# A change to a kernel

A Trainium2 kernel in Tile. Each change is traced through the code before it is run; then its result is given, and at the end why.

## The inputs

From the reference program:

~~~python
D_MODEL = 1024
BATCH = 1
SEQ = 1024
DEPTH = 2
N_MIXERS = 2
CONV_EXPAND = 2
CONV_WIDTH = D_MODEL * CONV_EXPAND
CONV_K = 3
HEAD_DIM = 64
HEADS_PER_GROUP = D_MODEL // HEAD_DIM
DILATED_GROUPS = ((128, 1), (512, 4), (2048, 16))
N_GROUPS = len(DILATED_GROUPS)
ATTN_WIDTH = HEADS_PER_GROUP * HEAD_DIM
QKV_COLS = N_GROUPS * 3 * ATTN_WIDTH
BLOCK = 128
N_BUCKETS = 32
MAX_DISTANCE = 2048
EPS = 1e-6
N_CONV_LAYERS = (DEPTH + 1) // 2
N_ATTN_LAYERS = DEPTH // 2
kernel_name = "hybrid_shortconv_dilated_attn_trunk"
_drawn_inputs = setup_inputs
def setup_inputs(seed: int = 0) -> dict:
    key = jax.random.key(seed)
    ks = jax.random.split(key, 12)
    f32 = jnp.float32
    nc, na = N_CONV_LAYERS, N_ATTN_LAYERS
    x = jax.random.normal(ks[0], (BATCH, SEQ, D_MODEL), f32)
    conv_norm = 1.0 + 0.1 * jax.random.normal(ks[1], (nc, D_MODEL), f32)
    conv_w_in = jax.random.normal(ks[2], (nc, D_MODEL, 4 * CONV_WIDTH), f32) * D_MODEL ** -0.5
    conv_w = jax.random.normal(ks[3], (nc, CONV_K, CONV_WIDTH), f32) * CONV_K ** -0.5
    conv_w_out = jax.random.normal(ks[4], (nc, CONV_WIDTH, D_MODEL), f32) * CONV_WIDTH ** -0.5
    attn_norm = 1.0 + 0.1 * jax.random.normal(ks[5], (na, D_MODEL), f32)
    attn_w_in = jax.random.normal(ks[6], (na, D_MODEL, QKV_COLS + ATTN_WIDTH), f32) * D_MODEL ** -0.5
    attn_q_gain = 1.0 + 0.1 * jax.random.normal(ks[7], (na, N_GROUPS, HEAD_DIM), f32)
    attn_k_gain = 1.0 + 0.1 * jax.random.normal(ks[8], (na, N_GROUPS, HEAD_DIM), f32)
    attn_w_out = jax.random.normal(ks[9], (na, ATTN_WIDTH, D_MODEL), f32) * ATTN_WIDTH ** -0.5
    rel_bias = 0.5 * jax.random.normal(ks[10], (N_BUCKETS, N_GROUPS * HEADS_PER_GROUP), f32)
    return {"x": x, "conv_norm": conv_norm, "conv_w_in": conv_w_in, "conv_w": conv_w,
            "conv_w_out": conv_w_out, "attn_norm": attn_norm, "attn_w_in": attn_w_in,
            "attn_q_gain": attn_q_gain, "attn_k_gain": attn_k_gain, "attn_w_out": attn_w_out,
            "rel_bias": rel_bias}
def setup_inputs(seed=0):
    import zlib
    import numpy as np
    out = dict(_drawn_inputs(seed))
    spreads = {}
    factors = {'attn_norm': 4.017, 'attn_q_gain': 8.0, 'attn_k_gain': 8.0}
    for name, (base, spread) in spreads.items():
        noise = np.random.default_rng([zlib.crc32(name.encode()), seed]).standard_normal(out[name].shape)
        drawn = base * np.exp(spread * noise) if base else spread * noise
        out[name] = __import__('jax').numpy.asarray(drawn.astype(out[name].dtype))
    for name, factor in factors.items():
        out[name] = (out[name] * factor).astype(out[name].dtype)
    return out
~~~

## The kernel

This version passes the check below.

~~~python
import math
from contextlib import ExitStack
import numpy as np
import concourse.bass as bass
import concourse.tile as tile
from concourse import mybir
from concourse._compat import with_exitstack
F32 = mybir.dt.float32
F32R = mybir.dt.float32r
I32 = mybir.dt.int32
AF = mybir.ActivationFunctionType
OP = mybir.AluOpType
AX = mybir.AxisListType
PSUM = bass.MemoryType.PSUM
DRAM = bass.MemoryType.DRAM
P = 128
D = 1024
S = 1024
KT = D // P
HALF = 512
E = 2048
NE = E // P
H = 16
HP = H // 2
G = 3
EPS = 1e-6
NEG = -1.0e30
@with_exitstack
def trunk(ctx: ExitStack, tc: tile.TileContext, a, out):
    nc = tc.nc
    consts = ctx.enter_context(tc.tile_pool(name="consts", bufs=1))
    dram = ctx.enter_context(tc.tile_pool(name="dram", bufs=1, space=DRAM))
    bigp = ctx.enter_context(tc.tile_pool(name="bigp", bufs=1))
    wp = ctx.enter_context(tc.tile_pool(name="wp", bufs=4))
    def const(name, shape):
        t = consts.tile(shape, F32, name=name)
        nc.gpsimd.dma_start(t, a[name])
        return t
    def load_w(src, n=1024):
        lo = wp.tile([P, 1024], F32R, name="wlo", tag="wlo", bufs=3)[:, :n]
        hi = wp.tile([P, 1024], F32R, name="whi", tag="whi", bufs=3)[:, :n]
        raw = wp.tile([P, 1024], F32, name="wraw", tag="wraw", bufs=2)[:, :n]
        nc.sync.dma_start(raw, src)
        nc.scalar.activation(hi, raw, AF.Copy)
        nc.vector.tensor_tensor(lo, raw, hi.bitcast(F32), op=OP.subtract)
        return hi, lo
    def rsqrt(pool, src, n, name, y=None):
        if y is None:
            y = pool.tile([P, n], F32, name=name, tag=name)
        t = pool.tile([P, n], F32, name=name + "t", tag=name + "t")
        nc.vector.tensor_scalar(y.bitcast(I32), src.bitcast(I32), -0.5, 1597463007.0, op0=OP.mult, op1=OP.add)
        for _ in range(3):
            nc.vector.tensor_tensor(t, y, y, op=OP.mult)
            nc.vector.scalar_tensor_tensor(t, t, -0.5, src, op0=OP.mult, op1=OP.mult)
            nc.vector.scalar_tensor_tensor(y, t, 1.5, y, op0=OP.add, op1=OP.mult)
        return y
    g1 = const("conv_norm", [P, KT])
    ident = const("ident", [P, P])
    ones = consts.tile([P, 1], F32, name="ones")
    nc.gpsimd.memset(ones, 1.0)
    ms2 = consts.tile([P, 24], F32, name="ms2")
    sqacc = consts.tile([P, S], F32, name="sqacc")
    def mean_square(pool, acc, ps, n, view):
        for j in range(n):
            nc.tensor.matmul(ps[:, j:j + 1], view(acc, j), ones, start=True, stop=True)
    bigs = ExitStack()
    big = bigs.enter_context(tc.tile_pool(name="big", bufs=1))
    h = big.tile([P, KT, 2, S], F32R, name="h", tag="big")
    y32 = bigp.tile([P, NE, S], F32, name="y32", tag="big")
    x1d = dram.tile([KT, P, S], F32, name="x1d")
    vecd = dram.tile([G, H, 512], F32, name="vecd")
    sk0 = dram.tile([H, P * 385], F32, name="sk0")
    sk1 = dram.tile([H, P * 385], F32, name="sk1")
    sk2 = dram.tile([H, P * 257], F32, name="sk2")
    szd = dram.tile([HP, P, S], F32, name="szd")
    yd = dram.tile([HP, P, S], F32, name="yd")
    od = dram.tile([HP, S, 2, 132], F32, name="od")
    with tc.tile_pool(name="rp", bufs=1) as rp, tc.tile_pool(name="cps", bufs=7, space=PSUM) as cps, \
            tc.tile_pool(name="cst", bufs=1, space=PSUM) as cst:
        R = rp.tile([P, S], F32, name="R")
        R2 = rp.tile([P, S], F32, name="R2")
        def load_x(hf):
            cs = slice(hf * HALF, hf * HALF + HALF)
            for kt in range(KT):
                xt = y32[:, 8 + kt, cs]
                nc.sync.dma_start(xt, a["x"][hf, kt])
                hi, lo = h[:, kt, 0, cs], h[:, kt, 1, cs]
                nc.scalar.activation(hi, xt, AF.Copy, scale=g1[:, kt:kt + 1])
                nc.vector.scalar_tensor_tensor(lo, xt, g1[:, kt:kt + 1], hi.bitcast(F32), op0=OP.mult,
                                               op1=OP.subtract)
                if kt == 0:
                    nc.scalar.activation(sqacc[:, cs], xt, AF.Square)
                else:
                    sq = cp.tile([P, HALF], F32, name="sq", tag="us")
                    nc.scalar.activation(sq, xt, AF.Square)
                    nc.gpsimd.tensor_tensor(sqacc[:, cs], sqacc[:, cs], sq, op=OP.add)
        def row_stats(hf):
            cs = slice(hf * HALF, hf * HALF + HALF)
            ps = cst.tile([P, HALF], F32, name="st", tag="st")
            mean_square(cp, sqacc, ps, 4, lambda t, j: t[:, hf * HALF + j * P:hf * HALF + (j + 1) * P])
            ms = cp.tile([P, 4], F32, name="ms", tag="ms")
            nc.vector.tensor_scalar(ms, ps[:, :4], 1.0 / D, EPS, op0=OP.mult, op1=OP.add)
            rt = rsqrt(cp, ms, 4, "rt")
            pb = cst.tile([P, HALF], F32, name="st", tag="st")
            for j in range(4):
                nc.tensor.transpose(pb[:, j * P:(j + 1) * P], rt[:, j:j + 1].to_broadcast([P, P]), ident)
            nc.scalar.activation(R[:, cs], pb, AF.Copy)
            nc.scalar.activation(R2[:, cs], R[:, cs], AF.Square)
        cw = const("conv_w", [P, NE, 3])
        g2 = const("attn_norm", [P, KT])
        def tables(vp, v):
            if v == 0:
                nc.gpsimd.dma_start(rel[:32], a["rel_bias"])
                nc.gpsimd.memset(rel[32:33], NEG)
            oh = vp.tile([33, 512], F32, name="oh", tag="oh", bufs=1)
            nc.gpsimd.dma_start(oh, a["onehot"][v])
            pv = cst.tile([P, HALF], F32, name="st", tag="st")
            nc.tensor.matmul(pv[:H], rel[:, v * H:(v + 1) * H], oh, start=True, stop=True)
            vs = vp.tile([H, 512], F32, name="vs", tag="vs", bufs=1)
            nc.scalar.activation(vs, pv[:H], AF.Copy)
            nc.gpsimd.dma_start(vecd[v], vs)
        def skew(v, h0):
            sk, w = ((sk0, 384), (sk1, 384), (sk2, 256))[v]
            nc.gpsimd.dma_start(sk[h0:h0 + 4].rearrange("h (i m) -> i h m", m=w + 1)[:, :, :w],
                                vecd[v, h0:h0 + 4][None, :, :w].to_broadcast([P, 4, w]))
        with tc.tile_pool(name="cp", bufs=2) as cp:
            rel = cp.tile([33, G * H], F32, name="rel", tag="rel", bufs=1)
            for e in range(NE):
                if e == 1:
                    for v in range(G):
                        tables(cp, v)
                elif 2 <= e < 14:
                    skew((e - 2) // 4, 4 * ((e - 2) % 4))
                vb = cp.tile([P, 2 + S], F32, name="vb", tag="vb")
                nc.gpsimd.memset(vb[:, 0:2], 0.0)
                us, sz, pB = {}, {}, {}
                W = {}
                def unit(k, hf):
                    evac(k, hf, products(k, hf))
                def products(k, hf):
                    cs = slice(hf * HALF, hf * HALF + HALF)
                    if k not in W:
                        W[k] = load_w(a["conv_w_in"][e, k])
                    whi, wlo = W[k]
                    ps = cps.tile([P, HALF], F32, name="pp", tag="pp")
                    for kt in range(KT):
                        ws = slice(kt * P, kt * P + P)
                        nc.tensor.matmul(ps, whi[:, ws], h[:, kt, 0, cs], start=(kt == 0), stop=False)
                        nc.tensor.matmul(ps, whi[:, ws], h[:, kt, 1, cs], start=False, stop=False)
                        nc.tensor.matmul(ps, wlo[:, ws], h[:, kt, 0, cs], start=False, stop=(kt == KT - 1))
                    return ps
                def evac(k, hf, ps):
                    cs = slice(hf * HALF, hf * HALF + HALF)
                    if k == 0:
                        us[hf] = cp.tile([P, HALF], F32, name="us", tag="us")
                        nc.vector.tensor_tensor(us[hf], ps, R2[:, cs], op=OP.mult)
                    elif k == 1:
                        nc.vector.tensor_tensor(vb[:, 2 + hf * HALF:2 + hf * HALF + HALF], ps, us[hf], op=OP.mult)
                    elif k == 2:
                        zs = cp.tile([P, HALF], F32, name="zs", tag="zs")
                        nc.vector.tensor_tensor(zs, ps, R[:, cs], op=OP.mult)
                        sz[hf] = cp.tile([P, HALF], F32, name="sz", tag="sz")
                        nc.scalar.activation(sz[hf], zs, AF.Silu)
                        nc.gpsimd.tensor_tensor(sz[hf], sz[hf], R[:, cs], op=OP.mult)
                    else:
                        t = cp.tile([P, HALF], F32, name="t", tag="t")
                        o = hf * HALF
                        nc.scalar.activation(t, vb[:, o:o + HALF], AF.Copy, scale=cw[:, e, 0:1])
                        nc.vector.scalar_tensor_tensor(t, vb[:, o + 1:o + 1 + HALF], cw[:, e, 1:2], t, op0=OP.mult,
                                                       op1=OP.add)
                        nc.vector.scalar_tensor_tensor(t, vb[:, o + 2:o + 2 + HALF], cw[:, e, 2:3], t, op0=OP.mult,
                                                       op1=OP.add)
                        nc.vector.tensor_tensor(t, ps, t, op=OP.mult)
                        nc.gpsimd.tensor_tensor(y32[:, e, cs], t, sz[hf], op=OP.mult)
                if e == 0:
                    for hf in range(2):
                        load_x(hf)
                        ps = {k: products(k, hf) for k in range(3)}
                        row_stats(hf)
                        for k in range(3):
                            evac(k, hf, ps[k])
                    unit(3, 0)
                    unit(3, 1)
                else:
                    for k in range(4):
                        for hf in range(2):
                            unit(k, hf)
    yhl = big.tile([P, NE, 2, HALF], F32R, name="yhl", tag="big")
    with tc.tile_pool(name="ops", bufs=7, space=PSUM) as ops, tc.tile_pool(name="op", bufs=3) as op, \
            tc.tile_pool(name="x1p", bufs=10) as x1p:
        x1t = {}
        h1 = None
        def split(hf):
            cs = slice(hf * HALF, hf * HALF + HALF)
            for kt in range(NE):
                hi, lo = yhl[:, kt, 0], yhl[:, kt, 1]
                nc.scalar.activation(hi, y32[:, kt, cs], AF.Copy)
                nc.vector.tensor_tensor(lo, y32[:, kt, cs], hi.bitcast(F32), op=OP.subtract)
        def make_h1(hf, dt):
            cs = slice(hf * HALF, hf * HALF + HALF)
            hi, lo = h1[:, dt, 0, cs], h1[:, dt, 1, cs]
            nc.scalar.activation(hi, x1t[hf, dt], AF.Copy, scale=g2[:, dt:dt + 1])
            nc.vector.scalar_tensor_tensor(lo, x1t[hf, dt], g2[:, dt:dt + 1], hi.bitcast(F32), op0=OP.mult,
                                           op1=OP.subtract)
        for hf in range(2):
            cs = slice(hf * HALF, hf * HALF + HALF)
            split(hf)
            if hf == 1:
                h1 = bigp.tile([P, KT, 2, S], F32R, name="h1", tag="big")
                for dt in range(KT):
                    make_h1(0, dt)
            for dt in range(KT):
                xt = op.tile([P, HALF], F32, name="xr", tag="xr")
                nc.gpsimd.dma_start(xt, a["x"][hf, dt])
                ps = ops.tile([P, HALF], F32, name="pp", tag="pp")
                for c in range(2):
                    whi, wlo = load_w(a["conv_w_out"][dt, c])
                    for k8 in range(8):
                        kt = c * 8 + k8
                        ws = slice(k8 * P, k8 * P + P)
                        nc.tensor.matmul(ps, whi[:, ws], yhl[:, kt, 0], start=(kt == 0), stop=False)
                        nc.tensor.matmul(ps, whi[:, ws], yhl[:, kt, 1], start=False, stop=False)
                        nc.tensor.matmul(ps, wlo[:, ws], yhl[:, kt, 0], start=False, stop=(kt == NE - 1))
                x1 = x1p.tile([P, HALF], F32, name="x1", tag="x1")
                x1t[hf, dt] = x1
                nc.vector.tensor_tensor(x1, ps, xt, op=OP.add)
                nc.gpsimd.dma_start(x1d[dt, :, cs], x1)
                if dt == 0:
                    nc.scalar.activation(sqacc[:, cs], x1, AF.Square)
                else:
                    sq = op.tile([P, HALF], F32, name="sq", tag="sq", bufs=2)
                    nc.scalar.activation(sq, x1, AF.Square)
                    nc.gpsimd.tensor_tensor(sqacc[:, cs], sqacc[:, cs], sq, op=OP.add)
                if hf == 1:
                    make_h1(1, dt)
    bigs.close()
    swap = const("swap", [P, P])
    gain = const("gain", [P, G, 2])
    nc.vector.tensor_scalar(gain[:, :, 0:1], gain[:, :, 0:1], 0.125, None, op0=OP.mult)
    rtok = consts.tile([P, 24], F32, name="rtok")
    er2 = consts.tile([P, 32], F32, name="er2")
    with tc.tile_pool(name="pp", bufs=3, space=PSUM) as pp, tc.tile_pool(name="sp", bufs=2, space=PSUM) as sp, \
            tc.tile_pool(name="ptp", bufs=1, space=PSUM) as ptp, tc.tile_pool(name="opp", bufs=2, space=PSUM) as opp, \
            tc.tile_pool(name="ap", bufs=2) as ap, tc.tile_pool(name="sm", bufs=2) as sm, \
            tc.manual_schedule(engines={mybir.EngineType.PE}):
        def temp(shape):
            t = ap.tile(shape, F32, name="tmp", tag="tmp", bufs=4)
            return t
        def raw_tile():
            t = ap.tile([P, HALF], F32, name="raw", tag="raw", bufs=4)
            return t
        def qk_tile(dt):
            t = ap.tile([P, S], dt, name="qk", tag="qk", bufs=10)
            return t
        R1 = sqacc
        def stats():
            ps = pp.tile([P, HALF], F32, name="pp", tag="pp")
            for g in range(G):
                mean_square(sm, sqacc, ps[:, 8 * g:], 8, lambda t, j: blk(t, g, j))
            nc.vector.tensor_scalar(ms2, ps[:, :24], 1.0 / D, EPS, op0=OP.mult, op1=OP.add)
            rsqrt(sm, ms2, 24, "rt", rtok)
        def spread():
            for hf in range(2):
                pb = pp.tile([P, HALF], F32, name="pp", tag="pp")
                for j in range(4):
                    b = hf * 4 + j
                    nc.tensor.transpose(pb[:, j * P:(j + 1) * P], rtok[:, b:b + 1].to_broadcast([P, P]), ident)
                nc.scalar.activation(R1[:, hf * HALF:(hf + 1) * HALF], pb, AF.Copy)
                pb2 = pp.tile([P, HALF], F32, name="pp", tag="pp")
                for j in range(4):
                    b = hf * 4 + j
                    nc.tensor.transpose(pb2[:, j * P:(j + 1) * P], ms2[:, b:b + 1].to_broadcast([P, P]), ident)
                mt = temp([P, HALF])
                nc.vector.transpose(mt.rearrange("p (c q) -> p c q", q=32), pb2.rearrange("p (c q) -> p c q", q=32))
                nc.vector.tensor_scalar(er2[:, hf * 16:(hf + 1) * 16],
                                        mt.rearrange("p (c q) -> p c q", q=32)[:, :, 0], EPS, None, op0=OP.mult)
        def blk(t, g, b):
            if g == 0:
                return t[:, b * P:(b + 1) * P]
            if g == 1:
                return t.rearrange("p (n s c) -> p c n s", n=2, c=4)[:, b // 2, b % 2]
            return t.rearrange("p (i r) -> p r i", r=8)[:, b]
        items = []
        marks = {}
        def item(load=None):
            it = {"load": load, "thunks": [], "w": None}
            items.append(it)
            return it
        def project(it, load, hfs, done):
            it = item(load) if it is None else it
            def kt_step(hf, kt):
                cs = slice(hf * HALF, hf * HALF + HALF)
                whi, wlo = it["w"]
                if kt == 0:
                    it["ps"] = pp.tile([P, HALF], F32, name="pp", tag="pp")
                ps = it["ps"]
                ws = slice(kt * P, kt * P + P)
                nc.tensor.matmul(ps, whi[:, ws], h1[:, kt, 0, cs], start=(kt == 0), stop=False)
                nc.tensor.matmul(ps, whi[:, ws], h1[:, kt, 1, cs], start=False, stop=False)
                nc.tensor.matmul(ps, wlo[:, ws], h1[:, kt, 0, cs], start=False, stop=(kt == KT - 1))
                if kt == KT - 1:
                    done(hf, ps)
            for hf in hfs:
                for kt in range(KT):
                    it["thunks"].append((0.645, lambda hf=hf, kt=kt: kt_step(hf, kt)))
        def proj_z(hp):
            def done(hf, ps):
                cs = slice(hf * HALF, hf * HALF + HALF)
                zs = temp([P, HALF])
                nc.vector.tensor_tensor(zs, ps, R1[:, cs], op=OP.mult)
                nc.scalar.activation(zs, zs, AF.Silu)
                nc.gpsimd.dma_start(szd[hp, :, cs], zs)
            project(None, lambda: load_w(a["wz"][hp]), (0, 1), done)
        QK = {}
        def proj_qk(hp, g):
            u = {}
            def done(which):
                def f(hf, ps):
                    if "st" not in u:
                        u["st"] = sm.tile([P, 2, 32], F32, name="st", tag="st")
                    raw = raw_tile()
                    u[which, hf] = raw
                    nc.scalar.activation(raw, ps, AF.Copy, scale=gain[:, g, which:which + 1])
                    sq = temp([P, HALF])
                    nc.scalar.activation(sq, ps, AF.Square)
                    nc.vector.tensor_reduce(out=u["st"][:, which, hf * 16:(hf + 1) * 16],
                                            in_=sq.rearrange("p (c q) -> p c q", q=32), op=OP.add, axis=AX.X,
                                            apply_transpose=True)
                return f
            for which in range(2):
                project(None, lambda which=which: load_w(a["wqk"][hp, g, which]), (0, 1), done(which))
            def norm():
                pst = pp.tile([P, HALF], F32, name="pp", tag="pp")
                nc.tensor.matmul(pst[:, :64], swap, u["st"].rearrange("p w c -> p (w c)"), start=True, stop=True)
                ag = sm.tile([P, 2, 32], F32, name="ag", tag="ag")
                nc.vector.scalar_tensor_tensor(ag, pst[:, :64].rearrange("p (w c) -> p w c", w=2), 1.0 / 64,
                                               er2[:, None, :].to_broadcast([P, 2, 32]), op0=OP.mult, op1=OP.add)
                u["ri"] = rsqrt(sm, ag.rearrange("p w c -> p (w c)"), 64, "ri")
                QK[hp, g] = [qk_tile(F32) for _ in range(2)] if g == 2 else [qk_tile(F32R) for _ in range(5)]
            def scale(which, hf):
                lo, up = slice(0, 64), slice(64, 128)
                t = QK[hp, g]
                cs = slice(hf * HALF, hf * HALF + HALF)
                raw = u[which, hf]
                rb = temp([P, HALF])
                nc.vector.transpose(rb.rearrange("p (c q) -> p c q", q=32),
                                    u["ri"][:, which * 32 + hf * 16:which * 32 + (hf + 1) * 16, None]
                                    .to_broadcast([P, 16, 32]))
                if g == 2:
                    nc.gpsimd.tensor_tensor(t[which][:, cs], raw, rb, op=OP.mult)
                    return
                q0, q1, ql, k0, k1 = t
                q0f, q1f, k0f, k1f = (x.bitcast(F32) for x in (q0, q1, k0, k1))
                nc.gpsimd.tensor_tensor(raw, raw, rb, op=OP.mult)
                if which == 0:
                    nc.scalar.activation(q0[lo, cs], raw[lo], AF.Copy)
                    nc.scalar.activation(q0[up, cs], raw[lo], AF.Copy)
                    nc.scalar.activation(q1[lo, cs], raw[up], AF.Copy)
                    nc.scalar.activation(q1[up, cs], raw[up], AF.Copy)
                    nc.vector.tensor_tensor(ql[lo, cs], raw[lo], q0f[lo, cs], op=OP.subtract)
                    nc.vector.tensor_tensor(ql[up, cs], raw[up], q1f[up, cs], op=OP.subtract)
                else:
                    nc.scalar.activation(k0[lo, cs], raw[lo], AF.Copy)
                    nc.scalar.activation(k1[up, cs], raw[up], AF.Copy)
                    nc.vector.tensor_tensor(k0[up, cs], raw[lo], k0f[lo, cs], op=OP.subtract)
                    nc.vector.tensor_tensor(k1[lo, cs], raw[up], k1f[up, cs], op=OP.subtract)
            return [norm] + [lambda w=w, hf=hf: scale(w, hf) for hf in range(2) for w in range(2)]
        VS = {}
        def proj_v(quad, g):
            it = item(lambda: (load_w(a["wv"][quad, g, 0]), load_w(a["wv"][quad, g, 1])))
            wide = {}
            def step(b, kt):
                if (quad, g) not in VS:
                    VS[quad, g] = ap.tile([P, 8, 256], F32, name="V", tag="V")
                V = VS[quad, g]
                if b % 2 == 0 and kt == 0:
                    wide["ps"] = pp.tile([P, 2, 256], F32, name="pp", tag="pp")
                ps = wide["ps"][:, b % 2]
                whi, wlo = it["w"][kt // 4]
                ws = slice((kt % 4) * 256, (kt % 4) * 256 + 256)
                hs, hl = blk(h1[:, kt, 0], g, b), blk(h1[:, kt, 1], g, b)
                nc.tensor.matmul(ps, hs, whi[:, ws], start=(kt == 0), stop=False)
                nc.tensor.matmul(ps, hs, wlo[:, ws], start=False, stop=False)
                nc.tensor.matmul(ps, hl, whi[:, ws], start=False, stop=(kt == KT - 1))
                if kt == KT - 1 and b % 2:
                    for j in (b - 1, b):
                        nc.scalar.activation(V[:, j], wide["ps"][:, j % 2], AF.Copy,
                                             scale=rtok[:, 8 * g + j:8 * g + j + 1])
            for b in range(8):
                for kt in range(KT):
                    it["thunks"].append((0.325, lambda b=b, kt=kt: step(b, kt)))
        flip = [0]
        def copy(dst, src):
            flip[0] += 1
            if flip[0] % 2:
                nc.vector.tensor_copy(dst, src)
            else:
                nc.scalar.activation(dst, src, AF.Copy)
        def attention(hp, g):
            u = {}
            quad = hp // 2
            lo, up = slice(0, 64), slice(64, 128)
            def begin():
                bt = []
                n = 128 if g == 2 else 256
                sk, w = ((sk0, 384), (sk1, 384), (sk2, 256))[g]
                for s in range(2):
                    b0 = ap.tile([P, 256], F32, name="bt", tag="bt", bufs=4)
                    nc.gpsimd.dma_start(b0[:, :n], sk[2 * hp + s, 127:127 + P * w]
                                        .rearrange("(i m) -> i m", m=w)[:, :n])
                    bt.append(b0)
                u["bt"] = bt
                if g == 2:
                    u["or"] = ap.tile([P, 8, 2, 132], F32, name="or", tag="or", bufs=1)
                    nc.gpsimd.dma_start(u["or"], od[hp].rearrange("(i r) g e -> i r g e", r=8))
                    u["sz"] = ap.tile([P, S], F32, name="sz", tag="sz")
                    nc.gpsimd.dma_start(u["sz"], szd[hp])
                u["nl"] = sm.tile([P, 8, 4], F32, name="nl", tag="nl", bufs=3)
            def nml(j, s):
                return u["nl"][:, j, s:s + 1], u["nl"][:, j, 2 + s:3 + s]
            def make(s, js, po_new, po_last, first):
                st = {}
                hs = lo if s == 0 else up
                def A():
                    if first:
                        begin()
                    t = QK[hp, g]
                    ps = sp.tile([P, 4, P], F32, name="ps", tag="ps")
                    xs = ap.tile([P, 4, P], F32, name="xs", tag="xs")
                    st["xs"] = xs
                    st["c"] = []
                    todo = []
                    for n, j in enumerate(js):
                        if g == 2:
                            nc.tensor.matmul(ps[:, n], blk(t[0], 2, j)[hs], blk(t[1], 2, j)[hs], start=True, stop=True)
                            x0, nk, vb = n, 1, [j]
                            bias = u["bt"][s][:, 0:128]
                        else:
                            alone = j == 0 if g == 0 else j % 2 == 0
                            x0, nk = 2 * n, 1 if alone else 2
                            vb = [j] if alone else [j - 1, j]
                            bias = u["bt"][s][:, 128:256] if alone else u["bt"][s]
                            ql, q, k = t[2], t[s], t[3 + s]
                            if g == 0:
                                kv = k[:, 0:256] if alone else k[:, (j - 1) * P:(j + 1) * P]
                            else:
                                kv = k.rearrange("p (m c) -> p c m", c=4)[:, j // 2]
                            out_ = ps[:, x0:x0 + 2]
                            nc.tensor.matmul(out_, blk(q, g, j), kv, start=True, stop=False)
                            nc.tensor.matmul(out_, blk(ql, g, j)[hs], kv[hs], start=False, stop=True)
                        st["c"] += [(x0 + i, j, vb[i], i == 0, i == nk - 1) for i in range(nk)]
                        todo.append((x0, nk, j, bias))
                    for x0, nk, j, bias in todo:
                        nm, L = nml(j, s)
                        x = xs[:, x0:x0 + nk].rearrange("p a b -> p (a b)")
                        nc.vector.tensor_tensor_reduce(out=x, in0=ps[:, x0:x0 + nk].rearrange("p a b -> p (a b)"),
                                                       in1=bias, op0=OP.add, op1=OP.min, scale=-1.0, scalar=3e38,
                                                       accum_out=nm)
                        nc.scalar.activation(x, x, AF.Exp, bias=nm, scale=-1.0, accum_out=L)
                def B():
                    pt = ptp.tile([P, 4, P], F32, name="pt", tag="pt")
                    n = len(st["c"])
                    for i, c in enumerate(st["c"]):
                        nc.tensor.transpose(pt[:, i], st["xs"][:, c[0]], ident)
                    pts = ap.tile([P, 4, P], F32, name="pts", tag="pts")
                    copy(pts[:, :n], pt[:, :n])
                    st["pts"] = pts
                def C():
                    if po_new:
                        u["po"] = opp.tile([P, 4, P], F32, name="po", tag="po")
                    po = u["po"]
                    V = VS[quad, g]
                    c0 = (hp % 2) * 128 + 64 * s
                    for i, (x, j, vb, f, l) in enumerate(st["c"]):
                        nc.tensor.matmul(po[:, j % 4, 64 * s:64 * s + 64], st["pts"][:, i], V[:, vb, c0:c0 + 64],
                                         start=f, stop=l)
                    if po_last:
                        finish(js[-1] // 4)
                return [A, B, C]
            def finish(q):
                if g < 2:
                    ow = ap.tile([P, 4, 132], F32, name="ow", tag="ow", bufs=1)
                    copy(ow[:, :, 0:128], u["po"])
                    nc.gpsimd.tensor_copy(ow[:, :, 128:132], u["nl"][:, 4 * q:4 * q + 4])
                    if g == 0:
                        nc.gpsimd.dma_start(od[hp, :, 0].rearrange("(b t) e -> t b e", b=8)[:, 4 * q:4 * q + 4], ow)
                    else:
                        for c in range(2):
                            nc.gpsimd.dma_start(od[hp, :, 1].rearrange("(n s c) e -> s c n e", n=2, c=4)[:, 2 * q + c],
                                                ow[:, 2 * c:2 * c + 2])
                    return
                r4 = slice(4 * q, 4 * q + 4)
                po, or_, nm, L = u["po"], u["or"], u["nl"][:, :, 0:2], u["nl"][:, :, 2:4]
                f = sm.tile([P, 4, 3, 2], F32, name="f", tag="f")
                den = sm.tile([P, 4, 3, 2], F32, name="den", tag="den")
                mx = sm.tile([P, 4, 1, 2], F32, name="mx", tag="mx")
                nc.vector.tensor_tensor(mx[:, :, 0], or_[:, r4, 0, 128:130], or_[:, r4, 1, 128:130], op=OP.min)
                nc.vector.tensor_tensor(mx[:, :, 0], mx[:, :, 0], nm[:, r4], op=OP.min)
                nc.vector.tensor_tensor(f[:, :, 0:2], mx.to_broadcast([P, 4, 2, 2]), or_[:, r4, :, 128:130],
                                        op=OP.subtract)
                nc.vector.tensor_tensor(f[:, :, 2], mx[:, :, 0], nm[:, r4], op=OP.subtract)
                nc.scalar.activation(f, f, AF.Exp)
                nc.vector.tensor_tensor(den[:, :, 0:2], f[:, :, 0:2], or_[:, r4, :, 130:132], op=OP.mult)
                nc.vector.tensor_tensor(den[:, :, 2], f[:, :, 2], L[:, r4], op=OP.mult)
                nc.vector.tensor_tensor(den[:, :, 0], den[:, :, 0], den[:, :, 1], op=OP.add)
                nc.vector.tensor_tensor(mx[:, :, 0], den[:, :, 0], den[:, :, 2], op=OP.add)
                nc.vector.reciprocal(mx, mx)
                nc.vector.tensor_tensor(f, f, mx.to_broadcast([P, 4, 3, 2]), op=OP.mult)
                oa, ob, oc = temp([P, 4, 2, 64]), temp([P, 4, 2, 64]), temp([P, 4, 2, 64])
                def weigh(eng, o, i, w):
                    eng.tensor_tensor(o, i, f[:, :, w, :, None].to_broadcast([P, 4, 2, 64]), op=OP.mult)
                weigh(nc.vector, oa, po.rearrange("p r (s e) -> p r s e", s=2), 2)
                weigh(nc.gpsimd, ob, or_[:, r4, 0, 0:128].rearrange("p r (s e) -> p r s e", s=2), 0)
                weigh(nc.gpsimd, oc, or_[:, r4, 1, 0:128].rearrange("p r (s e) -> p r s e", s=2), 1)
                nc.gpsimd.tensor_tensor(ob, ob, oc, op=OP.add)
                nc.vector.tensor_tensor(oa, oa, ob, op=OP.add)
                u["oa", q] = oa
            def D(q):
                pt = ptp.tile([P, 4, P], F32, name="pt", tag="pt")
                for rr in range(4):
                    nc.tensor.transpose(pt[:, rr], u["oa", q][:, rr].rearrange("p s e -> p (s e)"), ident)
                yv = u["sz"].rearrange("p (i r) -> p r i", r=8)[:, 4 * q:4 * q + 4]
                nc.vector.tensor_tensor(yv, pt, yv, op=OP.mult)
                if q == 1:
                    nc.gpsimd.dma_start(yd[hp], u["sz"])
            steps = []
            for q in range(2):
                for s in range(2):
                    for js in ([[4 * q, 4 * q + 1, 4 * q + 2, 4 * q + 3]] if g == 2 else
                               [[4 * q, 4 * q + 1], [4 * q + 2, 4 * q + 3]]):
                        first = not steps
                        po_new = s == 0 and js[0] == 4 * q
                        po_last = s == 1 and js[-1] == 4 * q + 3
                        steps.append(make(s, js, po_new, po_last, first))
                        if g == 2 and po_last:
                            steps[-1] += [lambda: None, lambda q=q: D(q)]
            return steps
        units = []
        for quad in range(4):
            for g in range(G):
                for hp in (2 * quad, 2 * quad + 1):
                    units.append((hp, g))
        def place(th, fs, gap):
            for i, f in enumerate(fs):
                th.insert((i + 1) * (gap - 1) + i, (0.15 if i == 0 else 0.0, f))
        pending = None
        for n, (hp, g) in enumerate(units):
            norm = proj_qk(hp, g)
            if pending is not None:
                place(items[pending[0]]["thunks"], pending[1], 4 if pending[2] else 8)
            pending = (len(items), norm, hp % 2 == 1)
            if hp % 2 == 0:
                proj_v(hp // 2, g)
            if n == 0:
                items[1]["thunks"].insert(4, (5.0, stats))
                items[1]["thunks"].append((2.0, spread))
                for i in range(HP):
                    proj_z(i)
            marks[hp, g] = len(items)
        y2 = {}
        def split_y(kt):
            if not y2:
                y2[-1] = bigp.tile([P, KT, 2, S], F32R, name="y2", tag="big")
            hl = y2[-1][:, kt]
            for hf in range(2):
                cs = slice(hf * HALF, hf * HALF + HALF)
                yt = raw_tile()
                nc.sync.dma_start(yt, yd[kt, :, cs])
                nc.scalar.activation(hl[:, 0, cs], yt, AF.Copy)
                nc.vector.tensor_tensor(hl[:, 1, cs], yt, hl[:, 0, cs].bitcast(F32), op=OP.subtract)
        part = {}
        def out1(dt):
            it = item(lambda: load_w(a["wo1"][dt], 768))
            def step(hf, kt):
                cs = slice(hf * HALF, hf * HALF + HALF)
                if dt == 0 and hf == 0 and kt == 0:
                    for i in range(6):
                        split_y(i)
                if hf == 0 and kt == 0:
                    part[dt] = qk_tile(F32)
                    nc.gpsimd.dma_start(part[dt], x1d[dt])
                whi, wlo = it["w"]
                if kt == 0:
                    it["ps"] = pp.tile([P, HALF], F32, name="pp", tag="pp")
                ps = it["ps"]
                ws = slice(kt * P, kt * P + P)
                hl = y2[-1][:, kt]
                nc.tensor.matmul(ps, whi[:, ws], hl[:, 0, cs], start=(kt == 0), stop=False)
                nc.tensor.matmul(ps, whi[:, ws], hl[:, 1, cs], start=False, stop=False)
                nc.tensor.matmul(ps, wlo[:, ws], hl[:, 0, cs], start=False, stop=(kt == 5))
                if kt == 5:
                    nc.vector.tensor_tensor(part[dt][:, cs], ps, part[dt][:, cs], op=OP.add)
            for hf in range(2):
                for kt in range(6):
                    it["thunks"].append((0.645, lambda hf=hf, kt=kt: step(hf, kt)))
        tail = len(items)
        for dt in range(KT):
            out1(dt)
        items[tail]["thunks"][:0] = [x for fn in pending[1] for x in ((1.5, lambda: None), (0.0, fn))]
        flat = []
        ends = {}
        for n, it in enumerate(items):
            if n == 0:
                flat.append((0, lambda it=it: it.update(w=it["load"]())))
            if n + 1 < len(items) and items[n + 1]["load"]:
                flat.append((0, lambda nx=items[n + 1]: nx.update(w=nx["load"]())))
            flat += it["thunks"]
            for k, v in marks.items():
                if v == n:
                    ends[k] = sum(c for c, _ in flat)
        pos = [0, 0.0]
        def fill(to):
            while pos[0] < len(flat) and pos[1] < to:
                c, f = flat[pos[0]]
                f()
                pos[0] += 1
                pos[1] += c
        LEAD = 14.0
        steps = []
        total = sum(c for c, _ in flat)
        for n, un in enumerate(units):
            st = attention(*un)
            t0 = ends[un] + LEAD
            t1 = ends[units[n + 1]] + LEAD if n + 1 < len(units) else t0 + 24.0
            for i, x in enumerate(st):
                steps.append((t0 + (t1 - t0) * i / len(st), (t1 - t0) / len(st), x))
        for k in range(len(steps) + 4):
            for lag in range(5):
                if 0 <= k - lag < len(steps) and lag < len(steps[k - lag][2]):
                    if k < len(steps):
                        fill(steps[k][0] + steps[k][1] * lag / 3)
                    with tc.high_priority(offset=400):
                        steps[k - lag][2][lag]()
        fill(1e9)
        split_y(6)
        split_y(7)
        w2 = [load_w(a["wo2"][i]) for i in range(2)]
        for dt in range(KT):
            ws = slice(dt * P, dt * P + P)
            for hf in range(2):
                cs = slice(hf * HALF, hf * HALF + HALF)
                ps = pp.tile([P, HALF], F32, name="pp", tag="pp")
                for i in range(2):
                    hl = y2[-1][:, 6 + i]
                    nc.tensor.matmul(ps, w2[i][0][:, ws], hl[:, 0, cs], start=(i == 0), stop=False)
                    nc.tensor.matmul(ps, w2[i][0][:, ws], hl[:, 1, cs], start=False, stop=False)
                    nc.tensor.matmul(ps, w2[i][1][:, ws], hl[:, 0, cs], start=False, stop=(i == 1))
                nc.vector.tensor_tensor(part[dt][:, cs], ps, part[dt][:, cs], op=OP.add)
                nc.sync.dma_start(out[dt, :, cs], part[dt][:, cs])
def t5_bucket(dist):
    d = np.maximum(dist, 1).astype(np.float32)
    large = 16 + (np.log(d / np.float32(16)) / np.float32(math.log(2048 / 16)) * np.float32(16)).astype(np.int32)
    return np.where(dist < 16, dist, np.minimum(large, 31))
def onehots():
    oh = np.zeros((G, 33, 512), np.float32)
    m = np.arange(512)
    n = 127 - m
    for v, (step, dil, ok) in enumerate([
            (255 - m, 1, m < 383),
            (255 - m, 4, m < 383),
            (n // 2, 16, (m < 255) & (n % 2 == 0))]):
        ok = ok & (step >= 0) & (step <= 128)
        row = np.where(ok, t5_bucket(np.clip(step, 0, 128) * dil), 32)
        oh[v, row, m] = 1.0
    return oh
def blocks(w, kt, n):
    k, c = w.shape
    return np.ascontiguousarray(w.reshape(k // (kt * P), kt, P, c // n, n).transpose(3, 0, 2, 1, 4)
                                .reshape(c // n, k // (kt * P), P, kt * n))
def kernel(x, conv_norm, conv_w_in, conv_w, conv_w_out, attn_norm, attn_w_in, attn_q_gain, attn_k_gain, attn_w_out,
           rel_bias):
    import concourse.bacc as bacc
    from concourse.bass_utils import run_bass_kernel_spmd
    f = np.ascontiguousarray
    xT = np.asarray(x)[0].T
    wi = np.asarray(conv_w_in)[0].reshape(D, 4, NE, P)
    aw = np.asarray(attn_w_in)[0]
    qkv = aw[:, :G * 3 * D].reshape(D, G, 3, D)
    sw = np.zeros((P, P), np.float32)
    for p in range(P):
        sw[p, (p // 64) * 64 + p % 32] = 1.0
        sw[p, (p // 64) * 64 + 32 + p % 32] = 1.0
    arrays = {
        "x": f(xT.reshape(KT, P, 2, HALF).transpose(2, 0, 1, 3)),
        "conv_norm": f(np.asarray(conv_norm)[0].reshape(KT, P).T),
        "attn_norm": f(np.asarray(attn_norm)[0].reshape(KT, P).T),
        "conv_w_in": f(wi[:, [2, 1, 3, 0]].reshape(KT, P, 4, NE, P).transpose(3, 2, 1, 0, 4).reshape(NE, 4, P, D)),
        "conv_w": f(np.asarray(conv_w)[0].reshape(3, NE, P).transpose(2, 1, 0)),
        "conv_w_out": blocks(np.asarray(conv_w_out)[0], 8, P),
        "wqk": f(qkv[:, :, 0:2].reshape(KT, P, G, 2, HP, P).transpose(4, 2, 3, 1, 0, 5).reshape(HP, G, 2, P, D)),
        "wv": f(qkv[:, :, 2].reshape(2, 4, P, G, 4, 256).transpose(4, 3, 0, 2, 1, 5).reshape(4, G, 2, P, D)),
        "wz": blocks(aw[:, G * 3 * D:], 8, P)[:, 0],
        "wo1": blocks(np.asarray(attn_w_out)[0, :768], 6, P)[:, 0],
        "wo2": f(np.asarray(attn_w_out)[0, 768:].reshape(2, P, D)),
        "gain": f(np.tile(np.stack([np.asarray(attn_q_gain)[0], np.asarray(attn_k_gain)[0]], 1), (1, 1, 2))
                  .transpose(2, 0, 1)),
        "rel_bias": f(np.asarray(rel_bias)),
        "onehot": onehots(),
        "ident": np.eye(P, dtype=np.float32),
        "swap": sw,
    }
    nc = bacc.Bacc("TRN2", target_bir_lowering=False, num_devices=1)
    args = {n: nc.dram_tensor(f"in_{n}", v.shape, mybir.dt.from_np(v.dtype), kind="ExternalInput").ap()
            for n, v in arrays.items()}
    o = nc.dram_tensor("out_x", (KT, P, S), F32, kind="ExternalOutput").ap()
    with tile.TileContext(nc, schedule_with_timeline_sim=True) as tc:
        trunk(tc, args, o)
    r = run_bass_kernel_spmd(nc, [{f"in_{n}": v for n, v in arrays.items()}], core_ids=[0])
    return f(r.results[0]["out_x"].reshape(D, S).T).reshape(1, S, D)
~~~

## The check

Each version is built for the chip and then run in the instruction-level simulator with its race detector on. The run must end, and the outputs must be finite and agree with the reference within bounds. A version can fail by a data race, a semaphore race, a deadlock, NaN or inf, wrong values, a read of memory that it has not written, or a refusal by the build. The simulator fills memory that was never written with NaN and refuses most reads of bytes that still belong to an earlier tile. Tile gives a tile its slot at its first write; tiles of one tag take their slots in the order in which the code first writes them, while other ready work may be reordered; a deadlock over slots is found when the kernel is built. The race detector takes semaphore waits and drains, with what follows from them, as order. Queue order serves between TensorE's matmuls and transposes, except in the row-tile case below; on another engine it does not order a compute instruction's write after an earlier compute instruction's read, whatever the distance. It also counts as data races, when nothing orders them, two engines on one PSUM bank and 32-partition quadrant, reads included; two matmuls from different row tiles of one tiling mode into one bank and quadrant; and two Pool instructions in which different Q7 cores both read or both write the same 16 partitions, the cores being counted from each operand's start partition. A wait on an engine's compute instruction covers its earlier compute instructions. Most reads of SBUF or PSUM bytes last written under another tensor's name are refused, padding included.

## Change 1, to the kernel above

~~~diff
--- before.py
+++ after.py
@@ -88,12 +88,13 @@
                 nc.scalar.activation(hi, xt, AF.Copy, scale=g1[:, kt:kt + 1])
                 nc.vector.scalar_tensor_tensor(lo, xt, g1[:, kt:kt + 1], hi.bitcast(F32), op0=OP.mult,
                                                op1=OP.subtract)
-                if kt == 0:
-                    nc.scalar.activation(sqacc[:, cs], xt, AF.Square)
-                else:
-                    sq = cp.tile([P, HALF], F32, name="sq", tag="us")
-                    nc.scalar.activation(sq, xt, AF.Square)
-                    nc.gpsimd.tensor_tensor(sqacc[:, cs], sqacc[:, cs], sq, op=OP.add)
+        def squares(hf):
+            cs = slice(hf * HALF, hf * HALF + HALF)
+            nc.scalar.activation(sqacc[:, cs], y32[:, 8, cs], AF.Square)
+            for kt in range(1, KT):
+                sq = y32[:, kt, cs]
+                nc.scalar.activation(sq, y32[:, 8 + kt, cs], AF.Square)
+                nc.gpsimd.tensor_tensor(sqacc[:, cs], sqacc[:, cs], sq, op=OP.add)
         def row_stats(hf):
             cs = slice(hf * HALF, hf * HALF + HALF)
             ps = cst.tile([P, HALF], F32, name="st", tag="st")
@@ -173,9 +174,11 @@
                         nc.vector.tensor_tensor(t, ps, t, op=OP.mult)
                         nc.gpsimd.tensor_tensor(y32[:, e, cs], t, sz[hf], op=OP.mult)
                 if e == 0:
+                    W[0] = load_w(a["conv_w_in"][0, 0])
                     for hf in range(2):
                         load_x(hf)
                         ps = {k: products(k, hf) for k in range(3)}
+                        squares(hf)
                         row_stats(hf)
                         for k in range(3):
                             evac(k, hf, ps[k])
@@ -236,7 +239,6 @@
     bigs.close()
     swap = const("swap", [P, P])
     gain = const("gain", [P, G, 2])
-    nc.vector.tensor_scalar(gain[:, :, 0:1], gain[:, :, 0:1], 0.125, None, op0=OP.mult)
     rtok = consts.tile([P, 24], F32, name="rtok")
     er2 = consts.tile([P, 32], F32, name="er2")
     with tc.tile_pool(name="pp", bufs=3, space=PSUM) as pp, tc.tile_pool(name="sp", bufs=2, space=PSUM) as sp, \
@@ -273,7 +275,7 @@
                 mt = temp([P, HALF])
                 nc.vector.transpose(mt.rearrange("p (c q) -> p c q", q=32), pb2.rearrange("p (c q) -> p c q", q=32))
                 nc.vector.tensor_scalar(er2[:, hf * 16:(hf + 1) * 16],
-                                        mt.rearrange("p (c q) -> p c q", q=32)[:, :, 0], EPS, None, op0=OP.mult)
+                                        mt.rearrange("p (c q) -> p c q", q=32)[:, :, 0], 8.0 * EPS, None, op0=OP.mult)
         def blk(t, g, b):
             if g == 0:
                 return t[:, b * P:(b + 1) * P]
@@ -282,6 +284,7 @@
             return t.rearrange("p (i r) -> p r i", r=8)[:, b]
         items = []
         marks = {}
+        y2 = {}
         def item(load=None):
             it = {"load": load, "thunks": [], "w": None}
             items.append(it)
@@ -333,7 +336,7 @@
                 pst = pp.tile([P, HALF], F32, name="pp", tag="pp")
                 nc.tensor.matmul(pst[:, :64], swap, u["st"].rearrange("p w c -> p (w c)"), start=True, stop=True)
                 ag = sm.tile([P, 2, 32], F32, name="ag", tag="ag")
-                nc.vector.scalar_tensor_tensor(ag, pst[:, :64].rearrange("p (w c) -> p w c", w=2), 1.0 / 64,
+                nc.vector.scalar_tensor_tensor(ag, pst[:, :64].rearrange("p (w c) -> p w c", w=2), 8.0 / 64,
                                                er2[:, None, :].to_broadcast([P, 2, 32]), op0=OP.mult, op1=OP.add)
                 u["ri"] = rsqrt(sm, ag.rearrange("p w c -> p (w c)"), 64, "ri")
                 QK[hp, g] = [qk_tile(F32) for _ in range(2)] if g == 2 else [qk_tile(F32R) for _ in range(5)]
@@ -351,7 +354,7 @@
                     return
                 q0, q1, ql, k0, k1 = t
                 q0f, q1f, k0f, k1f = (x.bitcast(F32) for x in (q0, q1, k0, k1))
-                nc.gpsimd.tensor_tensor(raw, raw, rb, op=OP.mult)
+                nc.vector.tensor_tensor(raw, raw, rb, op=OP.mult)
                 if which == 0:
                     nc.scalar.activation(q0[lo, cs], raw[lo], AF.Copy)
                     nc.scalar.activation(q0[up, cs], raw[lo], AF.Copy)
@@ -522,7 +525,10 @@
                 yv = u["sz"].rearrange("p (i r) -> p r i", r=8)[:, 4 * q:4 * q + 4]
                 nc.vector.tensor_tensor(yv, pt, yv, op=OP.mult)
                 if q == 1:
-                    nc.gpsimd.dma_start(yd[hp], u["sz"])
+                    if hp < 6:
+                        nc.gpsimd.dma_start(yd[hp], u["sz"])
+                    else:
+                        split_y(hp, u["sz"])
             steps = []
             for q in range(2):
                 for s in range(2):
@@ -542,12 +548,12 @@
                     units.append((hp, g))
         def place(th, fs, gap):
             for i, f in enumerate(fs):
-                th.insert((i + 1) * (gap - 1) + i, (0.15 if i == 0 else 0.0, f))
+                th.insert((5, 7, 10, 13, 16)[i] * gap + i, (0.15 if i == 0 else 0.0, f))
         pending = None
         for n, (hp, g) in enumerate(units):
             norm = proj_qk(hp, g)
             if pending is not None:
-                place(items[pending[0]]["thunks"], pending[1], 4 if pending[2] else 8)
+                place(items[pending[0]]["thunks"], pending[1], 1 if pending[2] else 2)
             pending = (len(items), norm, hp % 2 == 1)
             if hp % 2 == 0:
                 proj_v(hp // 2, g)
@@ -557,25 +563,42 @@
                 for i in range(HP):
                     proj_z(i)
             marks[hp, g] = len(items)
-        y2 = {}
-        def split_y(kt):
-            if not y2:
-                y2[-1] = bigp.tile([P, KT, 2, S], F32R, name="y2", tag="big")
-            hl = y2[-1][:, kt]
+        def load_y(kt):
+            t = qk_tile(F32)
+            nc.sync.dma_start(t, yd[kt])
+            return t
+        def split_y(kt, src):
+            if kt == 0:
+                hl = ap.tile([P, 2, S], F32R, name="V", tag="V")
+                y2[0] = [hl[:, 0], hl[:, 1]]
+            elif kt == 1:
+                y2[1] = [qk_tile(F32R), qk_tile(F32R)]
+            else:
+                if "t" not in y2:
+                    y2["t"] = bigp.tile([P, KT, 2, S], F32R, name="y2", tag="big")
+                y2[kt] = [y2["t"][:, kt, 0], y2["t"][:, kt, 1]]
+            hi, lo = y2[kt]
             for hf in range(2):
                 cs = slice(hf * HALF, hf * HALF + HALF)
-                yt = raw_tile()
-                nc.sync.dma_start(yt, yd[kt, :, cs])
-                nc.scalar.activation(hl[:, 0, cs], yt, AF.Copy)
-                nc.vector.tensor_tensor(hl[:, 1, cs], yt, hl[:, 0, cs].bitcast(F32), op=OP.subtract)
+                nc.scalar.activation(hi[:, cs], src[:, cs], AF.Copy)
+                nc.vector.tensor_tensor(lo[:, cs], src[:, cs], hi[:, cs].bitcast(F32), op=OP.subtract)
+        def early():
+            y2["raw"] = [load_y(0), load_y(1)]
+            split_y(0, y2["raw"][0])
+            split_y(1, y2["raw"][1])
+            y2["raw"] += [load_y(2), load_y(3)]
+        def late():
+            split_y(2, y2["raw"][2])
+            split_y(3, y2["raw"][3])
+            for kt in (4, 5):
+                split_y(kt, load_y(kt))
         part = {}
         def out1(dt):
             it = item(lambda: load_w(a["wo1"][dt], 768))
             def step(hf, kt):
                 cs = slice(hf * HALF, hf * HALF + HALF)
                 if dt == 0 and hf == 0 and kt == 0:
-                    for i in range(6):
-                        split_y(i)
+                    late()
                 if hf == 0 and kt == 0:
                     part[dt] = qk_tile(F32)
                     nc.gpsimd.dma_start(part[dt], x1d[dt])
@@ -584,10 +607,10 @@
                     it["ps"] = pp.tile([P, HALF], F32, name="pp", tag="pp")
                 ps = it["ps"]
                 ws = slice(kt * P, kt * P + P)
-                hl = y2[-1][:, kt]
-                nc.tensor.matmul(ps, whi[:, ws], hl[:, 0, cs], start=(kt == 0), stop=False)
-                nc.tensor.matmul(ps, whi[:, ws], hl[:, 1, cs], start=False, stop=False)
-                nc.tensor.matmul(ps, wlo[:, ws], hl[:, 0, cs], start=False, stop=(kt == 5))
+                hi, lo = y2[kt]
+                nc.tensor.matmul(ps, whi[:, ws], hi[:, cs], start=(kt == 0), stop=False)
+                nc.tensor.matmul(ps, whi[:, ws], lo[:, cs], start=False, stop=False)
+                nc.tensor.matmul(ps, wlo[:, ws], hi[:, cs], start=False, stop=(kt == 5))
                 if kt == 5:
                     nc.vector.tensor_tensor(part[dt][:, cs], ps, part[dt][:, cs], op=OP.add)
             for hf in range(2):
@@ -596,6 +619,7 @@
         tail = len(items)
         for dt in range(KT):
             out1(dt)
+        items[tail - 1]["thunks"].insert(8, (0.0, early))
         items[tail]["thunks"][:0] = [x for fn in pending[1] for x in ((1.5, lambda: None), (0.0, fn))]
         flat = []
         ends = {}
@@ -621,7 +645,7 @@
         for n, un in enumerate(units):
             st = attention(*un)
             t0 = ends[un] + LEAD
-            t1 = ends[units[n + 1]] + LEAD if n + 1 < len(units) else t0 + 24.0
+            t1 = ends[units[n + 1]] + LEAD if n + 1 < len(units) else t0 + 12.0
             for i, x in enumerate(st):
                 steps.append((t0 + (t1 - t0) * i / len(st), (t1 - t0) / len(st), x))
         for k in range(len(steps) + 4):
@@ -632,8 +656,6 @@
                     with tc.high_priority(offset=400):
                         steps[k - lag][2][lag]()
         fill(1e9)
-        split_y(6)
-        split_y(7)
         w2 = [load_w(a["wo2"][i]) for i in range(2)]
         for dt in range(KT):
             ws = slice(dt * P, dt * P + P)
@@ -641,10 +663,10 @@
                 cs = slice(hf * HALF, hf * HALF + HALF)
                 ps = pp.tile([P, HALF], F32, name="pp", tag="pp")
                 for i in range(2):
-                    hl = y2[-1][:, 6 + i]
-                    nc.tensor.matmul(ps, w2[i][0][:, ws], hl[:, 0, cs], start=(i == 0), stop=False)
-                    nc.tensor.matmul(ps, w2[i][0][:, ws], hl[:, 1, cs], start=False, stop=False)
-                    nc.tensor.matmul(ps, w2[i][1][:, ws], hl[:, 0, cs], start=False, stop=(i == 1))
+                    hi, lo = y2[6 + i]
+                    nc.tensor.matmul(ps, w2[i][0][:, ws], hi[:, cs], start=(i == 0), stop=False)
+                    nc.tensor.matmul(ps, w2[i][0][:, ws], lo[:, cs], start=False, stop=False)
+                    nc.tensor.matmul(ps, w2[i][1][:, ws], hi[:, cs], start=False, stop=(i == 1))
                 nc.vector.tensor_tensor(part[dt][:, cs], ps, part[dt][:, cs], op=OP.add)
                 nc.sync.dma_start(out[dt, :, cs], part[dt][:, cs])
 def t5_bucket(dist):
~~~

### Trace

1. The diff, hunk by hunk.
 - `load_x` loses its squares. New `squares(hf)` writes y32[:, 1..7, cs] as scratch, reads y32[:, 8..15, cs] and accumulates into `sqacc`.
 - At e == 0, `W[0]` is loaded before the x tiles, and `squares` runs after the products (tags wlo, whi, wraw).
 - The 0.125 on `gain` goes; 8.0 enters `er2` and `ag`.
 - One multiply of `raw` moves from Pool to VectorE.
 - `D` hands hp 6 and 7 straight to `split_y`.
 - `place` gets new positions.
 - `split_y(0)` takes a tile of tag "V"; `split_y(1)` takes two of tag "qk"; the rest use "big". `early` and `late` are added.
 - `early` goes to index 8 of `items[tail - 1]`; the last unit's span falls from 24 to 12.

2. Squares. Are y32[:, 1..7] free? Row e of y32 is written by `evac(3, hf)` of trip e. At e == 0 that writes row 0, which is not scratch. Row 1 is overwritten at e == 1, after its Pool read, under the same tile, so tile dependencies order it. The x rows 8..15 are overwritten from e == 8 on. For hf = 0, ACT writes sqacc[:, 0:512] first, then Pool adds kt 1..7; `row_stats(0)` reads after. All operands are SBUF, legal for Pool. Closed.

3. `W[0]` early. `W = {}` stands above in the same trip, and `products` tests `if k not in W`. The tag order k = 0, 1, 2 and then 3 is unchanged, with three slots. Closed.

4. Scaling. Before, q carried 1/8 through `gain`. Now ag = 8·(sum/64) + 8·EPS·ms, so `ri` is 1/√8 of its old value for q and for k, and the product carries 1/8. Sums of squares come from the unscaled `ps`, so gain does not enter them. Values agree.

5. The VectorE multiply `raw, raw, rb`: three SBUF operands of 128 partitions, all starting at partition 0. The start quadrants are equal. Legal.

6. `place`. Gap 1 gives inserts at 5, 8, 12, 16, 20 into a list of 16 growing to 20, the last at the end. Gap 2 gives 10, 15, 22, 29, 36 into 64. For unit 0 this is `proj_v(0, 0)`, after `spread`, which ends `items[1]`. For odd hp all five sit inside the item whose end sets `ends`, so QK is written before the attention begins. Closed.

7. `split_y(6, u["sz"])` reads sz after the q == 1 multiply; `y2["t"]` was allocated by `late` earlier. "big" needs `h1` released; its last readers are in `items[tail - 1]`, before `late` in TensorE code order. Closed.

8. Tag "qk", ten slots. At `early`, unit (7,1) holds at most five and (6,2) two; raw0, raw1 and hi of y2[1] make at most ten. Does lo wait for ever? It takes a slot that (7,1) frees, at the latest once its last A has run. What comes before that A on TensorE is settled by the times in step 10: the last A is at 8.8, before any out1 matmul. Closed.

9. Tag "V", `ap` with bufs=2. Tiles in write order are ..., V(3,0), V(3,1), V(3,2), then the tile of `split_y(0)`. It needs V(3,1)'s slot, since V(3,2) serves (6,2) and (7,2), which come later still. V(3,1)'s last readers are the C steps of attention (7,1): `nc.tensor.matmul(po..., st["pts"][:, i], V[:, vb, c0:c0 + 64])`. The pool section is under `tc.manual_schedule(engines={mybir.EngineType.PE})`, so TensorE keeps the order in which the code emits. Question: are those C steps emitted before the first matmul that reads y2[0]?

10. Times, with zero at the end of item f, the `which = 0` item of `proj_qk(7, 2)`. marks[(6,2)] is f's index, so ends[(6,2)] = 0. Item tail-1 costs 16·0.645 = 10.32. `items[tail]` opens with 5·1.5 = 7.5 of norm spacers, so `out1(0)` step (0, 0) stands at 17.82; its twelve steps cost 7.74, and ends[(7,2)] = 25.56.
 Attention (7,1) has 8 steps ending at LEAD = 14. They start after item c, so the span is d 10.32 + e 20.95 + f 10.32 = 41.59, spacing 5.2. Its last A is at 14 - 5.2 = 8.8.
 Attention (6,2) has 4 steps from 14 to 39.56, spacing 6.39.
 With K the last step of (7,1), its C runs at k = K+2, lag 2, after `fill(14 + 6.39 + 4.26)` = `fill(24.65)`. The C of step K-1 runs at k = K+1, lag 2, after `fill(14 + 4.26)` = `fill(18.26)`.
 `fill` emits a thunk while pos[1] < to; 17.82 < 18.26, so out1 step (0, 0) is already emitted before C of K-1, and eleven out1 steps before C of K.

11. What that step needs: `hi, lo = y2[kt]` with kt = 0, then `nc.tensor.matmul(ps, whi[:, ws], hi[:, cs], ...)`. hi is the V-tag tile, written by ACT in `early` (emitted near 5.2). That write waits for V(3,1)'s release, which needs C of K-1 and K, both behind this matmul on TensorE. Does `high_priority(offset=400)` lift the C steps ahead? It surrounds the steps, but the manual schedule of PE exists to keep the emitted order, and nothing printed says that priority overrides it. Other engines may reorder ready work, but none can free V(3,1). This is a cycle: matmul y2[0], ACT split, slot of V(3,1), C of (7,1), TensorE order, matmul y2[0].

12. Check against `proj_v(3, 2)`, which reuses V(3,0)'s slot the same way. Attention (7,0)'s last C stands at end(a) + 14 + 2.58·5/3 = 18.3, and `proj_v(3, 2)` starts at about 30.96 on the same scale. Thus the ordinary reuse has its readers emitted earlier, whereas the new tile's use comes about 6.8 too soon.

13. Forecast. Arithmetic, scratch and operands hold. The slot cycle over tag "V" is fixed by the emission order and does not depend on timing, so the build should find a deadlock. The doubt left is whether priority can move TensorE's manual order.

Verdict before the run: it deadlocks (chance of passing: 12 in 100).

### Result

The version deadlocked.

~~~text
DeadlockException: Deadlock detected!
Tile V_16733 (needed by I-16734, InstActivation from kernel.py::583) is waiting for a slot of tag 'V' (without tag= or offset=, a tile's tag is its name) of pool 'ap' (bufs=2); all of that tag's slots are held by V_15286, V_16228.
Tile wraw_17314 (needed by I-17315, InstDMACopy from kernel.py::43) is waiting for a slot of tag 'wraw' (without tag= or offset=, a tile's tag is its name) of pool 'wp' (bufs=2); all of that tag's slots are held by wraw_17057, wraw_17168.
Tile whi_17056 (needed by I-17059, InstActivation from kernel.py::44) is waiting for a slot of tag 'whi' (without tag= or offset=, a tile's tag is its name) of pool 'wp' (bufs=3); all of that tag's slots are held by whi_16670, whi_16799, whi_16968.
Tile qk_17172 (needed by I-17173, InstDMACopy from kernel.py::604) is waiting for a slot of tag 'qk' (without tag= or offset=, a tile's tag is its name) of pool 'ap' (bufs=10); all of that tag's slots are held by qk_16299, qk_16300, qk_16729, qk_16738, qk_16739, qk_16826, qk_16827, qk_16893, qk_16973, qk_17061.
If the tiles on a line above must be live at the same time, raise bufs= for their tag or give some of them another tag.
  line 728, in kernel: with tile.TileContext(nc, schedule_with_timeline_sim=True) as tc:
~~~

## Trying a fix

Steps 9 to 11 found it: V_16733 is the tile of `split_y(0)`, needed by ACT I-16734, while both slots of 'V' stay held by V_15286 and V_16228. The wraw, whi and qk lines follow from the stalled TensorE. y2[0] needs storage that no later C step must free.

~~~diff
--- before.py
+++ after.py
@@ -569,8 +569,5 @@
             return t
         def split_y(kt, src):
-            if kt == 0:
-                hl = ap.tile([P, 2, S], F32R, name="V", tag="V")
-                y2[0] = [hl[:, 0], hl[:, 1]]
-            elif kt == 1:
+            if kt == 1:
                 y2[1] = [qk_tile(F32R), qk_tile(F32R)]
             else:
@@ -585,8 +582,8 @@
         def early():
             y2["raw"] = [load_y(0), load_y(1)]
-            split_y(0, y2["raw"][0])
             split_y(1, y2["raw"][1])
             y2["raw"] += [load_y(2), load_y(3)]
         def late():
+            split_y(0, y2["raw"][0])
             split_y(2, y2["raw"][2])
             split_y(3, y2["raw"][3])
~~~

y2[0] moves to the unused row 0 of the "big" tile, which waits only for `h1`, whose TensorE readers all precede out1. `early` still loads y0 to y3 and splits y1. The raw tile of y0 keeps its "qk" slot until `late`; two tiles of (6,2), two of (7,2), two of y2[1] and four parts make ten, and later parts find (6,2) and (7,2) freed. SBUF does not grow. A hidden race or value fault remains possible. Chance of passing: 87 in 100.

The patched version passed the check.

The run confirms that the slot cycle is gone, and the check found no second fault behind it; the patched version was not run on a chip. The patch cures the fault: `y2[0]` now sits in storage that no C step has to free. It gives up the early split of y0, which moves behind `h1` into `late`, while y1 is still split early.

## Why change 1 failed

A slot stays taken until its tile's last reader is done, and under `tc.manual_schedule` TensorE keeps the order in which the code emits. Both come from the code and the message. Before the change only `proj_v` wrote tiles of tag "V", with the old readers emitted ahead of the new tile's matmuls, and `split_y` wrote its two parts only into "big", which waits for `h1` and for no attention step.

On a chip. The build stops while the instructions are being ordered, so no program exists and nothing reaches a chip.

The trace in hindsight. Steps 9 to 11 decided it, by the right cause. Recounted, 17.82, 18.26, 24.65 and the eleven earlier out1 steps hold.

Step 3, "with three slots": wlo and whi have three, wraw has `bufs=2`. Step 12 leaves out the 0.15 norm thunk: "2.58" is 20.79 / 8 = 2.60, and "about 30.96" is 31.11; its 18.3 and its finding stand.

Step 11's open doubt, whether `high_priority(offset=400)` lifts the C steps past TensorE's order, rested on no printed line. The deadlock shows that they were not lifted. Step 8's closing of tag "qk" fits the message, whose listed holders likely include no tile of (7,1), and the patched version passed with ten slots.

To carry over. When a change puts a new tile on an existing tag while one engine keeps emission order, compute where the slot's last reader and the new tile's first consumer are emitted on that engine. If all of that tag's slots are held and no other one can come free first, a consumer emitted ahead of that reader closes a cycle.
